# Row-sum accumulation on the TensorEngine: output layout, matmul width and accumulator seeding for the two KL sums

A Trainium2 kernel in Tile, reviewed for correctness before it was run.

## The reference

~~~python
import numpy as np
def setup_inputs():
    batch, dim = 1024, 4096
    p = np.random.rand(batch, dim).astype(np.float32) + 1e-8
    p = p / np.sum(p, axis=-1, keepdims=True)
    q = np.random.rand(batch, dim).astype(np.float32) + 1e-8
    q = q / np.sum(q, axis=-1, keepdims=True)
    return {"p": p, "q": q}
def reference(p: np.ndarray, q: np.ndarray) -> np.ndarray:
    m = 0.5 * (p + q)
    kl_pm = np.sum(p * np.log(p / (m + 1e-8) + 1e-8), axis=-1)
    kl_qm = np.sum(q * np.log(q / (m + 1e-8) + 1e-8), axis=-1)
    return (0.5 * (kl_pm + kl_qm)).astype(np.float32)
import numpy as _np_drawn
_drawn = setup_inputs
def setup_inputs():
    _np_drawn.random.seed(12609776)
    return _drawn()
~~~

## The kernel before

This version passed the check below.

~~~python
from contextlib import ExitStack
import concourse.bass as bass
import concourse.tile as tile
from concourse import bass_utils, mybir
from concourse.masks import make_identity
from concourse._compat import with_exitstack
SHIFT = 6634.0
MMN = 512
SW = 1536
AW = 256
@with_exitstack
def kernel_body(
    ctx: ExitStack,
    tc: tile.TileContext,
    p: bass.AP,
    q: bass.AP,
    out: bass.AP,
):
    nc = tc.nc
    P = nc.NUM_PARTITIONS
    Alu = mybir.AluOpType
    Act = mybir.ActivationFunctionType
    AX = mybir.AxisListType.X
    n_rows, n_cols = p.shape
    assert q.shape == (n_rows, n_cols)
    assert n_rows % P == 0
    n_rg = n_rows // P
    fp32 = mybir.dt.float32
    fp16 = mybir.dt.float16
    pv = p.rearrange("(p g) d -> g p d", g=n_rg)
    qv = q.rearrange("(p g) d -> g p d", g=n_rg)
    ov = out.rearrange("(p g) -> p g", g=n_rg)
    assert n_cols == 4096
    widths = {
        0: [256, 384, 512, 640, 896, 1408],
        1: [1280, 1408, 1408],
        2: [1792, 2304],
        n_rg - 2: [2560, 1536],
        n_rg - 1: [2048, 1152, 640, 256],
    }
    pieces = []
    for g in range(n_rg):
        col = 0
        for w in widths.get(g, [2048, 2048]):
            pieces.append((g, col, w))
            col += w
        assert col == n_cols
    HW = 1
    AHEAD = 8
    N = len(pieces)
    small = ctx.enter_context(tc.tile_pool(name="small", bufs=1))
    big = ctx.enter_context(tc.tile_pool(name="big", bufs=AHEAD + 2))
    lnp = ctx.enter_context(tc.tile_pool(name="lnp", bufs=4))
    mid = ctx.enter_context(tc.tile_pool(name="mid", bufs=4))
    psp = ctx.enter_context(tc.tile_pool(name="psp", bufs=2, space=bass.MemoryType.PSUM))
    psa = ctx.enter_context(tc.tile_pool(name="psa", bufs=2, space=bass.MemoryType.PSUM))
    ctx.enter_context(tc.manual_schedule())
    tiles = {}
    def load(i):
        g, c0, w = pieces[i]
        csl = slice(c0, c0 + w)
        if i < HW:
            t = small.tile([P, 2, w], fp32, tag=f"pq32_{i}")
            nc.sync.dma_start(out=t[:, 0, :], in_=pv[g, :, csl])
            nc.scalar.dma_start(out=t[:, 1, :], in_=qv[g, :, csl])
        else:
            t = big.tile([P, 2, w], fp16, tag="pq")
            nc.gpsimd.dma_start(out=t[:, 0, :], in_=pv[g, :, csl])
            nc.gpsimd.dma_start(out=t[:, 1, :], in_=qv[g, :, csl])
        tiles[i] = t
    tiny_t = small.tile([P, 1], fp32, tag="tiny")
    nc.vector.memset(tiny_t, 1e-30)
    epsc_t = small.tile([P, 1], fp32, tag="epsc")
    nc.vector.memset(epsc_t, SHIFT * 1e-8)
    load(0)
    warm = small.tile([P, 1], fp32, tag="warm")
    nc.scalar.activation(out=warm, in_=tiny_t, func=Act.Ln, bias=tiny_t, scale=1.0)
    load(1)
    res = small.tile([P, n_rg], fp32, tag="res")
    ident = small.tile([P, P], fp16, tag="ident")
    make_identity(nc, ident)
    load(2)
    load(3)
    half = small.tile([P, P], fp16, tag="half")
    nc.gpsimd.tensor_scalar(
        out=half, in0=ident, scalar1=0.5, scalar2=0.0, op0=Alu.mult, op1=Alu.add
    )
    for i in range(4, AHEAD):
        load(i)
    sums = {}
    def add_up(i):
        _, _, w = pieces[i]
        pq = tiles[i]
        out_ = []
        if i < HW:
            s = small.tile([P, w], fp32, tag=f"s32_{i}")
            nc.vector.tensor_tensor(out=s, in0=pq[:, 0, :], in1=pq[:, 1, :], op=Alu.add)
            out_.append((0, w, s))
        else:
            parts = -(-w // SW)
            o = 0
            for part in range(parts):
                n = -(-(w - o) // (parts - part) // 128) * 128
                s = psp.tile([P, SW], fp32, tag="s")
                for b in range(0, n, MMN):
                    m = min(MMN, n - b)
                    for t in range(2):
                        nc.tensor.matmul(
                            out=s[:, b : b + m],
                            lhsT=ident,
                            rhs=pq[:, t, o + b : o + b + m],
                            start=t == 0,
                            stop=t == 1,
                        )
                out_.append((o, n, s))
                o += n
        sums[i] = out_
    accs = {}
    def reduce_on_pe(i, ab, o, n, first, final):
        g = pieces[i][0]
        if g not in accs:
            acc = psa.tile([P, MMN], fp32, tag="acc")
            accs[g] = acc
        todo = [(t, b) for t in range(2) for b in range(o, o + n, AW)]
        for k, (t, b) in enumerate(todo):
            m = min(AW, o + n - b)
            nc.tensor.matmul(
                out=accs[g][:, :m],
                lhsT=half,
                rhs=ab[:, t, b : b + m],
                start=first and k == 0,
                stop=final and k == len(todo) - 1,
            )
    def fold(g, into):
        nc.vector.tensor_reduce(out=into, in_=accs[g][:, :AW], axis=AX, op=Alu.add)
    add_up(0)
    folded = None
    for i, (g, c0, w) in enumerate(pieces):
        last = i == N - 1
        first_of_g = c0 == 0
        if i + AHEAD < N:
            load(i + AHEAD)
        ab = lnp.tile([P, 2, w], fp16, tag="ab")
        nc.scalar.activation(out=ab, in_=tiles[i], func=Act.Ln, bias=tiny_t, scale=SHIFT)
        work = []
        for o, n, s in sums[i]:
            c = mid.tile([P, SW], fp16, tag="c")
            nc.scalar.activation(
                out=c[:, :n], in_=s[:, :n], func=Act.Ln, bias=epsc_t, scale=SHIFT * 0.5
            )
            work.append((o, n, c))
        if not last:
            add_up(i + 1)
        for o, n, c in work:
            v = ab[:, :, o : o + n]
            nc.vector.tensor_tensor(
                out=v,
                in0=v,
                in1=c[:, :n].unsqueeze(1).to_broadcast([P, 2, n]),
                op=Alu.subtract,
            )
            if last:
                acc_last = small.tile([P, 2], fp32, tag="acc_last")
                nc.vector.tensor_tensor_reduce(
                    out=v, in0=tiles[i], in1=v, scale=0.5, scalar=0.0,
                    op0=Alu.mult, op1=Alu.add, accum_out=acc_last[:, 1:2],
                )
                continue
            nc.vector.tensor_tensor(
                out=v, in0=tiles[i][:, :, o : o + n], in1=v, op=Alu.mult
            )
            reduce_on_pe(
                i, ab, o, n,
                first=first_of_g and o == 0,
                final=(i == N - 2 or i + 1 < N and pieces[i + 1][0] != g) and o + n == w,
            )
        if first_of_g and g > 0:
            fold(g - 1, res[:, g - 1 : g])
        if last:
            fold(g, acc_last[:, 0:1])
            nc.vector.tensor_tensor(
                out=res[:, g : g + 1], in0=acc_last[:, 0:1], in1=acc_last[:, 1:2], op=Alu.add
            )
    nc.sync.dma_start(out=ov, in_=res)
_INS = ['p', 'q']
_OUTS = [((1024,), 'float32')]
def kernel(**inputs):
    import numpy as _np
    import concourse.bacc as _bacc
    import concourse.tile as _tile
    from concourse import mybir as _mybir
    from concourse.bass_utils import run_bass_kernel_spmd as _run
    nc = _bacc.Bacc("TRN2", target_bir_lowering=False, num_devices=1)
    arrays, args = {}, []
    for name in _INS:
        a = _np.ascontiguousarray(inputs[name])
        if a.dtype.kind in "iu":
            a = a.astype(_np.int64)
        arrays[f"in_{name}_dram"] = a
        args.append(nc.dram_tensor(f"in_{name}_dram", a.shape, _mybir.dt.from_np(a.dtype), kind="ExternalInput").ap())
    for i, (shape, dtype) in enumerate(_OUTS):
        dt = _mybir.dt.from_np(_np.dtype(dtype))
        args.append(nc.dram_tensor(f"out_{i}_dram", shape, dt, kind="ExternalOutput").ap())
    with _tile.TileContext(nc) as tc:
        kernel_body(tc, *args)
    r = _run(nc, [arrays], core_ids=[0])
    got = tuple(r.results[0][f"out_{i}_dram"] for i in range(len(_OUTS)))
    return got[0]
~~~

## The change

The row sums of the weighted log ratios are formed by multiplying with a 0.5-scaled identity and accumulating in one PSUM bank per row group. The change narrows the accumulator to 64 columns and widens each matmul to up to 512 columns. The output pattern steps back to the same 64 columns for every block, so each matmul folds its blocks as it streams. A matmul with an all-zero stationary operand opens each group, so that every later block adds onto a valid zero. Fewer matmuls are issued, and the final `tensor_reduce` reads 64 columns instead of 256.

~~~diff
--- before.py
+++ after.py
@@ -6,9 +6,9 @@
 from concourse._compat import with_exitstack
 SHIFT = 6634.0
 MMN = 512
 SW = 1536
-AW = 256
+AW = 64
 @with_exitstack
 def kernel_body(
     ctx: ExitStack,
     tc: tile.TileContext,
@@ -86,8 +86,10 @@
         out=half, in0=ident, scalar1=0.5, scalar2=0.0, op0=Alu.mult, op1=Alu.add
     )
     for i in range(4, AHEAD):
         load(i)
+    zero = small.tile([P, P], fp16, tag="zero")
+    nc.vector.memset(zero, 0.0)
     sums = {}
     def add_up(i):
         _, _, w = pieces[i]
         pq = tiles[i]
@@ -120,16 +122,18 @@
         g = pieces[i][0]
         if g not in accs:
             acc = psa.tile([P, MMN], fp32, tag="acc")
             accs[g] = acc
-        todo = [(t, b) for t in range(2) for b in range(o, o + n, AW)]
+        todo = [(t, b) for t in range(2) for b in range(o, o + n, MMN)]
+        if first:
+            nc.tensor.matmul(out=accs[g][:, :AW], lhsT=zero, rhs=ab[:, 0, :AW], start=True, stop=False)
         for k, (t, b) in enumerate(todo):
-            m = min(AW, o + n - b)
+            m = min(MMN, o + n - b)
             nc.tensor.matmul(
-                out=accs[g][:, :m],
+                out=accs[g][:, :AW].unsqueeze(1).to_broadcast([P, m // AW, AW]),
                 lhsT=half,
                 rhs=ab[:, t, b : b + m],
-                start=first and k == 0,
+                start=False,
                 stop=final and k == len(todo) - 1,
             )
     def fold(g, into):
         nc.vector.tensor_reduce(out=into, in_=accs[g][:, :AW], axis=AX, op=Alu.add)
~~~

## The check

The check is the build for the chip, then a run in the instruction-level simulator with its race detector on. The run must end, and the outputs must be finite and agree with the reference within bounds. The ways it can end:

A. it passes
B. a data race: two accesses to the same memory (SBUF, PSUM or DRAM) that nothing orders, a PSUM bank conflict among them
C. a semaphore race: a wait that different increments can meet, or an increment or clear that is not ordered with a wait and can change what the wait sees
D. deadlock or hang: instructions wait on each other for ever, whether the build finds the cycle, the simulator stops, or the run times out
E. NaN or inf turns up in an output or on the way
F. wrong values: finite, but they differ from the reference by more than the check allows
G. a read of memory that was never written or still holds another tile's data, or an access out of bounds
H. the build refuses the kernel: no space, an operand or instruction that the hardware rules do not allow, or a check of the builder such as low-precision accumulation
I. the chip stops the program with an error

## The review, before the run

**Least trusted place: the folded output.** `out=accs[g][:, :AW].unsqueeze(1).to_broadcast([P, m // AW, AW])` gives the middle dimension step 0. For m = 512, one instruction names each of 64 PSUM words eight times. The sum is right only if each write reads back what the same instruction stored 64 columns earlier.

The Trainium skill's PSUM page describes accumulation per element, driven by the written bit. On that reading the fold could work on silicon, but the page does not state the case of one instruction repeating an address. A simulator may instead gather the old output through the pattern, add the whole product and store it back. Then all eight blocks see the same old value and only the last store survives. Nothing in the kernel guards against that.

Numbers for a group of two 2048-wide pieces:
- Each piece has two 1024-wide parts, and each part has 2 tensors × 2 matmuls of 512. That is 16 matmuls carrying 8192 products per row.
- With last-store-wins, each matmul contributes 64 products, so 1024 of 8192 remain. The row result is about one eighth of the right one: finite, and far outside any plausible bound.
- The last piece goes through `tensor_tensor_reduce` and stays right, but it is only 256 columns of one group.

**Builder rules.** The output is `[128, m/64, 64]` against an rhs of `[128, m]`. Element counts agree, so a free-size check passes. A strict shape check, or a ban on step-0 outputs, would refuse it. The same `unsqueeze(1).to_broadcast` idiom was accepted before, but only as an input.

**Block counts.** All widths and part sizes are multiples of 128: 1408 gives 512+512+384, 2560 gives two parts of 1280, 2304 gives two of 1152, and 1792 gives two of 896. Hence `m // AW` is exact and no columns are dropped. Each matmul stays within 512 columns and one bank.

**Seeding.** The `lhsT=zero ... start=True` matmul clears the bank's bits, then writes and sets exactly columns 0–63. All later matmuls use `start=False` and touch only those columns. `first` is true once per group (`first_of_g and o == 0`). The seed reads `ab[:, 0, :AW]`, already written by the multiply for that part. The values are finite, because the `tiny_t` bias keeps Ln away from zero, so 0 × value is 0. Safe.

**Stop and final.** The `final` expression is unchanged. The last matmul of the group's last part stops it, and for the last group that is piece N-2. Safe.

**PSUM space and reuse.** `psp` takes 2 × 3 banks and `psa` 2 × 1, eight in all and unchanged. Group g+1's seed reuses the slot of g-1. `fold(g - 1, ...)` is issued during group g's first piece, ahead of that seed, and Tile orders the read against the write. The fold reads columns 0–63, all seeded. No deadlock, collision or unwritten read found.

**The zero tile.** It has its own tag in `small`, 256 bytes per partition. The Vector memset precedes every use and Tile adds the wait. Nothing rewrites it.

**`ab` reuse.** TensorE still reads `ab` after the Vector multiply, and the seed is one more tracked reader. With `lnp` at four buffers, the dependencies follow program order. Safe.

**Semaphores.** None are written by hand, and the loads are unchanged.

**Numerics.** Accumulation is fp32 over more terms per column. `half` holds 0.5 exactly, and the fp16 products are the same as before. Fine if the fold really adds.

Everything but the repeated output address closes. A correct result needs sequential read-modify-write inside one matmul, and no line of the kernel secures that.

Chances: A 37%, B 2%, C 1%, D 1%, E 1%, F 42%, G 2%, H 13%, I 1%.

Forecast: F

## The result

The version was refused by the build.

~~~text
AssertionError: Matmult output 0 (acc_129): the access pattern [[512, 128], [0, 4], [1, 64]] ([step, count] pairs, steps in elements) names some elements more than once. No semaphore wait can go between two writes of one instruction, and bass does not define which of them stays (an accumulating DMA loses additions). Name each element once, or split the instruction into several, each waiting for the one before to complete.
  line 209, in kernel: kernel_body(tc, *args)
  line 176, in kernel_body: reduce_on_pe(
  line 131, in reduce_on_pe: nc.tensor.matmul(
~~~

## Why

**The fault.** The refused operand is the output of the folded matmul in `reduce_on_pe`: `out=accs[g][:, :AW].unsqueeze(1).to_broadcast([P, m // AW, AW])`. The `unsqueeze(1)` adds a dimension, and `to_broadcast` gives it step 0 and count `m // AW`. With a count above 1, the operand names the same 64 accumulator words again for every block.

**The arithmetic of the message.** The tool prints `[[512, 128], [0, 4], [1, 64]]`.
- The first pair is the row of `acc`, `MMN` = 512 elements, over 128 partitions.
- The last pair is the 64 columns of `AW`.
- The middle pair is the broadcast: step 0, count 4, so m = 4 × 64 = 256.

This fits the first folded matmul the code reaches. Piece 0 has w = 256, and `add_up(0)` takes the `i < HW` branch and gives one part (0, 256). `range(o, o + n, MMN)` then yields only b = 0, and `m = min(MMN, o + n - b)` is 256. The seed before it writes plain `accs[g][:, :AW]`, which repeats nothing, so the seed cannot be the refused instruction.

Later trips would fare no better. Every part is a multiple of 128 wide, so m is at least 128 and the count at least 2. All folded matmuls repeat their output, and the kernel cannot be built with this pattern at any piece.

**Why the builder objects.** It requires an output to name each element once, because no wait can go between two writes of one instruction. The fold needs each block to add onto what the same instruction stored 64 columns earlier, which is the behaviour the builder calls undefined. The check is made while the matmul is being traced, so no simulation took place.

**Repair.** None is shown. The smallest one, not run, goes back to one matmul per block:
- `todo` steps by `AW` instead of `MMN`.
- `m = min(AW, o + n - b)`.
- `out=accs[g][:, :m]`.

Each output then names its elements once, and accumulation runs across instructions. The earlier version did exactly this with `AW = 256` and passed. This cures the fault rather than silencing the check, because no addition depends any longer on order inside one instruction.

The value of `AW` decides the cost. With 64, a 1024-wide part needs 2 × 16 = 32 matmuls, against 8 in the earlier version. With 256 the earlier count returns, plus one seed per group if the seed stays, and so does the wider `tensor_reduce`. With either value the fold's gain in matmul count is given up.

**Lines that have nothing to do with it.** The `zero` tile and its memset, the seed matmul, `start=False`, the `stop` expression and `fold` play no part in the refusal. The seed may stay or go. Without it, `start=first and k == 0` must come back.

**Not settled.** Nothing shows what the simulator would compute for a repeated matmul output, so the estimate of one eighth of the sum is neither confirmed nor refuted. Nor does any run show that the rest of the change would pass once the pattern is replaced.

## On a chip

The evidence does not settle whether a chip would give wrong sums. The Trainium skill's PSUM page says that a matmul without the first flag adds where an element's written bit is set, but it does not cover one instruction that visits the same element several times. The tool message says that bass does not define which write stays, and its remark on lost additions is about DMAs.

## The review in hindsight

The review found the cause: the step-0 dimension of the output, with "one instruction names each of 64 PSUM words eight times". It even wrote that "a ban on step-0 outputs, would refuse it". It then chose F at 42% and gave H only 13%.

The step that went wrong was to rate the pattern as likely to get past the builder, so that most of the weight went to what a simulator might store. The question was how the version fails first, and the build comes before any simulation. A repeated output is visible in the pattern when the instruction is traced: step 0, count above 1.

The review's own remark that the idiom "was accepted before, but only as an input" was the clue to weigh. The passing version showed that broadcast reads are allowed and gave no evidence for broadcast writes. A read may repeat an element without ambiguity, while a repeated write needs an order that one instruction does not state.

Its example with m = 512 was sound arithmetic, but the first folded matmul reached has m = 256, hence the count of 4. Its checks of the block counts and the seed are not contradicted by the result.

## What to carry to other kernels

When a change moves a broadcast from an input to an output, write out its [step, count] pairs and look for step 0 with a count above 1. The builder refuses a matmul output that names an element more than once, even where the aim is to accumulate. Accumulate across separate matmuls, as the version that passed did. If a suspect operand can be judged when the instruction is built, weigh a refusal before working out wrong values.
